# A change to a kernel

A Trainium2 kernel in raw Bass. Each change is traced through the code before it is run; then its result is given, and at the end why.

## The inputs

From the reference program:

~~~python
D_MODEL = 1024
BATCH = 1
SEQ = 256
DEPTH = 2
DEC_BATCH = 1
DEC_SEQ = 256
PAST_LEN = 128
N_MIXERS = 2
N_A_LAYERS = (DEPTH + 1) // 2
N_B_LAYERS = DEPTH // 2
N_HEADS = 4
HEAD_DIM = D_MODEL // N_HEADS
CHUNK = 128
N_GATE_COLS = 4 * N_HEADS
M_INIT = -1e30
HEAD_NORM_EPS = 1e-6
CONV_W = 3
N_EXPERTS = 16
N_GROUPS = 4
EXPERTS_PER_GROUP = N_EXPERTS // N_GROUPS
TOP_K = 2
D_EXPERT = 256
LN_EPS = 1e-5
ALPHA = (2.0 * DEPTH) ** 0.25
BETA = (8.0 * DEPTH) ** -0.25
kernel_name = "hybrid_mlstm_shortconv_grouped_moe_encoder"
F32 = jnp.float32
_drawn_inputs = setup_inputs
def setup_inputs(seed: int = 0) -> dict:
    key = jax.random.key(seed)
    ks = jax.random.split(key, 20)
    d = D_MODEL
    i_bias = _normal(ks[5], (N_A_LAYERS, 2, N_HEADS), 0.1)
    f_bias = jnp.linspace(3.0, 6.0, N_HEADS, dtype=F32)[None, None, :] + _normal(ks[6], (N_A_LAYERS, 2, N_HEADS), 0.1)
    b_gate = jnp.stack([i_bias, f_bias], axis=2).reshape(N_A_LAYERS, N_GATE_COLS)
    return {
        "x_prompt": _normal(ks[0], (BATCH, SEQ, d), 1.0),
        "x_sample": _normal(ks[1], (DEC_BATCH, DEC_SEQ, d), 1.0),
        "router_w": _normal(ks[2], (d, N_EXPERTS), d ** -0.5),
        "router_b": _normal(ks[3], (N_EXPERTS,), 0.01),
        "mlstm_w_in": _normal(ks[4], (N_A_LAYERS, d, 4 * d + N_GATE_COLS), d ** -0.5),
        "mlstm_b_gate": b_gate,
        "mlstm_norm_g": 1.0 + _normal(ks[7], (N_A_LAYERS, d), 0.02),
        "mlstm_w_out": _normal(ks[8], (N_A_LAYERS, d, d), BETA * d ** -0.5),
        "conv_w_in": _normal(ks[9], (N_B_LAYERS, d, 3 * d), d ** -0.5),
        "conv_w": _normal(ks[10], (N_B_LAYERS, CONV_W, d), CONV_W ** -0.5),
        "conv_w_out": _normal(ks[11], (N_B_LAYERS, d, d), BETA * d ** -0.5),
        "ln1_g": 1.0 + _normal(ks[12], (DEPTH, d), 0.02),
        "ln1_b": _normal(ks[13], (DEPTH, d), 0.02),
        "moe_w_gu": _normal(ks[14], (DEPTH, N_EXPERTS, d, 2 * D_EXPERT), d ** -0.5),
        "moe_w_down": _normal(ks[15], (DEPTH, N_EXPERTS, D_EXPERT, d), BETA * D_EXPERT ** -0.5),
        "ln2_g": 1.0 + _normal(ks[16], (DEPTH, d), 0.02),
        "ln2_b": _normal(ks[17], (DEPTH, d), 0.02),
    }
def setup_inputs(seed=0):
    import zlib
    import numpy as np
    out = dict(_drawn_inputs(seed))
    spreads = {}
    factors = {}
    for name, (base, spread) in spreads.items():
        noise = np.random.default_rng([zlib.crc32(name.encode()), seed]).standard_normal(out[name].shape)
        drawn = base * np.exp(spread * noise) if base else spread * noise
        out[name] = __import__('jax').numpy.asarray(drawn.astype(out[name].dtype))
    for name, factor in factors.items():
        out[name] = (out[name] * factor).astype(out[name].dtype)
    return out
~~~

## The kernel

This version passes the check below. Parts that the changes do not touch are left out, as marked.

~~~python
from contextlib import ExitStack
import concourse.bass as bass
from concourse import mybir
ALU = mybir.AluOpType
ACT = mybir.ActivationFunctionType
AX = mybir.AxisListType
F32 = mybir.dt.float32
F32R = mybir.dt.float32r
I32 = mybir.dt.int32
U32 = mybir.dt.uint32
P = 128
NO_ROW = 2048.0
NEG = -1e30
class Steps:
    def __init__(self, engine, sem):
        self.engine, self.sem, self.n, self.turn = engine, sem, 0, 0
# ... lines 17 to 19 left out
    def wait(self, but=0):
        self.engine.wait_ge(self.sem, self.turn + self.n - but)
    def loop(self, turn, per_turn):
        self.turn, self.before, self.per_turn = turn * per_turn, self.n, per_turn
    def end(self, turns):
        assert self.n - self.before == self.per_turn, (self.n - self.before, self.per_turn)
        self.turn, self.n = 0, self.before + turns * self.per_turn
def trunk(nc, x_prompt, x_sample, router_w, router_b, mlstm_w_in, mlstm_b_gate, mlstm_norm_g, mlstm_w_out,
          conv_w_in, conv_w, conv_w_out, ln1_g, ln1_b, moe_w_gu, moe_w_down, ln2_g, ln2_b,
          y_prompt, y_sample, PLACES=P):
    S = x_prompt.shape[1]
    D = x_prompt.shape[2]
    T = 2 * S
    NT = T // P
    KC = D // P
    E = moe_w_gu.shape[1]
# ... lines 36 to 43 left out
    UNIT = 2048
    CG = 512
# ... lines 46 to 48 left out
    SPLIT_CONV = MIX1_UNITS + 2 * E
    HL_CREDIT = 2
    BANK_CREDIT = 8
    RING1, RINGM, RING2 = 4, 12, 6
    phases = [(RING1, MIX1_UNITS), (RINGM, MOE_UNITS), (RING2, MIX2_UNITS), (RINGM, MOE_UNITS)]
    before = []
# ... lines 55 to 60 left out
    with ctx:
        def sb(name, shape, dt=F32):
            return ctx.enter_context(nc.sbuf_tensor(name, shape, dt))
        def sem(name):
            return ctx.enter_context(nc.semaphore(name))
# ... lines 66 to 70 left out
        ln_g = sb("ln_g", [P, D])
        ln_b = sb("ln_b", [P, D])
        temp = sb("temp", [P, 3072])
        ident = sb("ident", [P, P])
        pick_head = sb("pick_head", [NH, NH, P])
        mask_fw, mask_bw = ln_b[:, 0:S], ln_b[:, S:2 * S]
        earlier = sb("earlier", [P, P], F32R)
# ... lines 78 to 91 left out
        taps = sb("taps", [P, 3, KC])
# ... lines 93 to 96 left out
        stats = sb("stats", [P, NT, 2, 6])
        mean_var = sb("mean_var", [P, NT, 2])
# ... lines 99 to 121 left out
        ps = ctx.enter_context(nc.psum_tensor("ps", [P, 8, 512], F32))
        x_dram = [nc.dram_tensor(f"x_of_experts_{n}", (T, D), F32, kind="Internal").ap() for n in range(2)]
        y_dram = [nc.dram_tensor(f"expert_out_{n}", (2 * T, D), F32, kind="Internal").ap() for n in range(2)]
        def raw(slot):
            return arena[:, slot * UNIT:(slot + 1) * UNIT]
# ... lines 127 to 161 left out
            temp[:, 2816 + 16 * n:2832 + 16 * n] for n in range(8))
        r_tops = temp[:, 2944:3072].rearrange("p (k n) -> p k n", k=2)
        r_gated = temp[:, 2752:2784].rearrange("p (k n) -> p k n", k=2)
        r_rank = temp[:, 2560:2688].rearrange("p (k n) -> p k n", k=2)
# ... lines 166 to 172 stand in the diff
        u_T = words(7 * UNIT, 2048).rearrange("p (c t) -> p c t", c=4)
        conv_T = words(8 * UNIT, 2048).rearrange("p (c t) -> p c t", c=4)
        g_T = words(9 * UNIT, 4096).rearrange("p (c t) -> p c t", c=KC)
        late_xT = words(3 * UNIT, 1024).rearrange("p (c s) -> p c s", c=KC)
# ... lines 177 to 184 left out
        s_hl = sem("unit_multiplied")
        s_bank = sem("bank_summed")
        s_free = sem("bank_evacuated")
        s_tr = sem("tile_half_transposed")
        s_xth = sem("xt_hi_ready")
        s_xtl = sem("xt_lo_ready")
# ... lines 191 to 225 left out
        s_xr = sem("x_tile_ready")
        s_xr3 = sem("x_last_tile_ready")
        s_st_x = sem("x_stored")
        s_out = sem("output_stored")
# ... lines 230 to 235 stand in the diff
        s_rexp = sem("router_exps_ready")
        s_chosen = sem("experts_chosen")
        s_rank = sem("places_multiplied")
# ... lines 239 to 252 left out
        s_ht = sem("hidden_transposed_read")
        s_dn = sem("down_multiplied")
        s_ye = sem("expert_result_read")
# ... lines 256 to 262 stand in the diff
        s_glx = sem("g_lo_ready")
        s_dve = sem("vector_steps")
        s_pool = sem("gpsimd_steps")
# ... lines 266 to 269 left out
        def raw_count(phase, u, turn=0):
            ring = phases[phase][0]
            return (turn + (before[phase][u % ring] + u // ring + 1)) * 16
        def wait_bank(eng, group, unit, c):
            if c < 3:
                eng.wait_ge(s_bank, group * 3 + (c + 1))
            else:
                eng.wait_ge(s_hl, unit + (HL_CREDIT + 1))
        def wait_x(eng, call, t):
            if t < NT - 1:
                eng.wait_ge(s_xr, (NT - 1) * call + t + 1)
            else:
                eng.wait_ge(s_xr3, call + 1)
        block = ctx.enter_context(nc.Block())
        @block.sync
        def _(sp):
# ... lines 286 to 288 left out
            def load(slot, src, k):
                sp.dma_start(raw(slot).rearrange("p (k n) -> p k n", k=k), src).then_inc(s_raw[slot], 16)
            w_in, w_out, cw_in, cw_out = mlstm_w_in[0], mlstm_w_out[0], conv_w_in[0], conv_w_out[0]
            for t in range(NT):
                sp.dma_start(x_in[:, t, :], x_tiles[t]).then_inc(s_x[t], 16)
                if t == 0:
                    sp.dma_start(gate_w[:, :, :], w_in[:, 4 * D:4 * D + 16].rearrange("(k p) n -> p k n", p=P)
                                 ).then_inc(s_par, 16)
                    sp.dma_start(gate_b[:, :], mlstm_b_gate.rearrange("o n -> n o")).then_inc(s_par, 16)
            u = 0
            for half in range(2):
                for part in range(4):
                    for kh in range(2):
                        if u >= RING1:
                            sp.wait_ge(s_lo, u - RING1 + 1)
                        load(u % RING1, rows4(w_in, 4 * kh, part * D + half * CG), 4)
                        u += 1
            for half in range(2):
                for kh in range(2):
                    sp.wait_ge(s_lo, u - RING1 + 1)
# ... lines 309 to 316 left out
            def expert_loads(layer, turn, first):
# ... lines 318 to 321 left out
                for j, k in (in_turn if first else later):
                    e = turn * 4 + j
                    u = 3 * j + k
                    if first and u in (9, 10):
                        if u == 9:
                            stores(2 * layer, tiles(x_dram[layer]), zn, s_st_x)
                            sp.wait_ge(s_st_x, 64 * (layer + 1))
                            sp.wait_ge(s_gat[0], 16 * (E // 2) * layer + 16)
                    elif first and layer == 0:
                        if u < RING1:
                            sp.wait_ge(s_lo, MIX1_UNITS - RING1 + 1 + u)
                        else:
                            sp.wait_ge(s_tr, 16)
                    elif first:
                        if u < RING2:
                            last = max(v for v in range(MIX2_UNITS) if v % RING2 == u)
                            sp.wait_ge(s_lo, SPLIT_CONV + last + 1)
                        else:
                            sp.wait_ge(s_glx, KC)
                    elif k < 2:
                        sp.wait_ge(s_lo, turn * 8 + (split_phase - 8 + 2 * j + k + 1))
                    else:
                        sp.wait_ge(s_dn, turn * 4 + (16 * layer - 4 + j + 1))
# ... lines 345 to 349 left out
            def late_loads(layer):
                L = late[layer]
                sp.wait_ge(s_routed, 1 + layer)
                n = sp.value_load(most[0:1, 0:1], min_val=0, max_val=T)
                with sp.If(n > PLACES):
                    sp.wait_ge(s_lo, SPLIT0[layer] + 2 * E)
                    sp.wait_ge(s_dn, 16 * layer + E)
                    for r in range(1, ROUNDS):
                        with sp.Fori(0, E) as e:
                            sp.wait_ge(L["free"], e + ((r - 1) * E + 1))
# ... lines 360 to 364 left out
                            sp.dma_start(raw(2).rearrange("p (k n) -> p k n", k=2),
                                         dn.rearrange("(k p) n -> p k n", p=P)).then_inc(L["w"], 16)
                    sp.wait_ge(L["free"], E * (ROUNDS - 1) + 1)
                    sp.wait_ge(L["sca"], 16 * E * (ROUNDS - 1))
            def come_back(layer):
                sp.wait_ge(s_st_x, 64 * (layer + 1))
                sp.wait_ge(s_lo, SPLIT0[layer] + 2 * E)
                sp.dma_start(x_back, x_dram[layer].rearrange("(t p) d -> p t d", p=P)).then_inc(s_xb, 16)
# ... lines 373 to 380 stand in the diff
            late_loads(0)
            order = [(cw_in, part * D + half * CG) for half in range(2) for part in (1, 2, 0)]
            order += [(cw_out, half * CG) for half in range(2)]
            def conv_load(u):
                w, c0 = order[u // 2]
                load(u % RING2, rows4(w, 4 * (u % 2), c0), 4)
            for u in range(RING2):
                if u % 3 < 2:
                    sp.wait_ge(s_lo, SPLIT0[0] + 2 * (12 + u // 3) + u % 3 + 1)
                else:
                    sp.wait_ge(s_dn, 12 + u // 3 + 1)
                conv_load(u)
            come_back(0)
            for u in range(RING2, MIX2_UNITS):
                sp.wait_ge(s_lo, SPLIT_CONV + u - RING2 + 1)
# ... lines 396 to 402 left out
            sp.wait_ge(s_out, 64)
        @block.tensor
        def _(pe):
# ... lines 406 to 409 left out
            def transpose_halves(stage, source, ready):
                for t in range(NT):
                    ready(t)
                    if stage == 0 and t == 2:
                        pe.wait_ge(s_nrow, 32)
                        pe.transpose(ps[:, 7, 0:4 * KC], norm_rows, ident[0:4 * KC, 0:4 * KC]).then_inc(s_nct, 1)
                    if stage == 0 and t == 3:
                        pe.wait_ge(s_ncol, 1)
                    for half in range(2):
                        if stage == 1 and half == 1:
                            pe.wait_ge(s_hb, 8)
                        for c in range(4):
                            f0 = (4 * half + c) * P
# ... lines 423 to 425 left out
            def unit_features(s, kh, bank0, before_bank, count):
                for c in range(4):
                    before_bank(c)
                    for k in range(4):
                        w = slice(k * CG + c * P, k * CG + (c + 1) * P)
                        x = 4 * kh + k
                        ins = products(ps[:, bank0 + c, :],
                                       [(w_hi[:, s, w], xt_hi[:, x, :]), (w_hi[:, s, w], xt_lo[:, x, :]),
                                        (w_lo[:, s, w], xt_hi[:, x, :])],
                                       kh == 0 and k == 0, kh == 1 and k == 3)
                    if c == 3:
                        ins.then_inc(s_hl, 1)
                    elif count:
                        ins.then_inc(s_bank, 1)
            def unit_tokens(s, kh, bank0, before_bank, count):
                for t in range(NT):
# ... lines 442 to 450 left out
                    if t == 3:
                        ins.then_inc(s_hl, 1)
                    elif count:
# ... lines 454 to 458 left out
                                    (w_l[:, k, :], xt_hi[:, k, tok])], k == 0, k == KC - 1)
                return ins
            def spin(n, bank):
# ... lines 462 to 467 stand in the diff
            transpose_halves(0, x_in, lambda t: pe.wait_ge(s_x[t], 16))
            pe.wait_ge(s_small, 2)
            pe.wait_ge(s_xtl, 8)
            small_times(gate_w_hi, gate_w_lo, slice(0, T)).then_inc(s_gmm, 1)
            pe.wait_ge(s_gb, 1)
            for kind in range(4):
                ins = pe.matmul(ps[0:NH, 4 + kind, :], ident[0:16, kind * NH:(kind + 1) * NH], gates_T,
# ... lines 475 to 484 left out
            with pe.Fori(0, 2) as half:
                for g in range(4):
                    for kh in range(2):
# ... lines 488 to 492 left out
                        else:
                            wait = nothing
                        (unit_features if g < 2 else unit_tokens)(kh, kh, 4 * (g % 2), wait, kh == 1)
# ... lines 496 to 548 left out
            def out_projection(layer, first_unit, first_bank, chunks_ready=0):
# ... lines 550 to 562 left out
                def raw_T(t, half):
                    pe.wait_ge(s_sum, 2 * NT * layer + (t + 1 if half == 0 else NT + t + 1))
                    for c in range(4):
                        f0 = (4 * half + c) * P
# ... lines 567 to 706 left out
            def late_experts(layer):
# ... lines 708 to 710 left out
                with pe.If(n > PLACES):
                    pe.wait_ge(s_ye, E * layer + E)
                    pe.nop().then_inc(L["free"], 1)
                    for r in range(1, ROUNDS):
# ... lines 715 to 720 left out
                        with pe.Fori(0, E) as e:
# ... lines 722 to 740 left out
                            for half in range(2):
                                for k in range(2):
                                    ins = pe.matmul(ps[:, 5 + half, :], h_T[:, 0, k, :],
                                                    raw(2)[:, k * D + half * CG:k * D + (half + 1) * CG],
# ... lines 745 to 747 left out
                            pe.nop().then_inc(L["free"], 1)
            router(0)
            experts(0)
# ... lines 751 to 762 stand in the diff
                tok = slice(b * S, (b + 1) * S)
                for c in chunks:
                    for k in range(4):
                        w = slice(k * CG + c * P, k * CG + (c + 1) * P)
# ... lines 767 to 771 left out
                    if b == 1 and c == 3:
                        ins.then_inc(s_hl, 1)
                    elif b == 1 and kh == 1:
# ... lines 775 to 786 stand in the diff
            conv_T(2)
            pe.wait_ge(s_lo, SPLIT_CONV + 2)
            request_features(1, 0, range(2))
            conv_T(3)
            request_features(1, 0, range(2, 4))
            pe.wait_ge(s_xtl, 24)
            request_features(0, 1, range(4))
            request_features(1, 1, range(4))
            for half in range(2):
                for g in range(3):
                    for kh in range(2):
                        if half == 0 and g == 0:
# ... lines 799 to 813 stand in the diff
                act.wait_ge(s_raw[slot], loaded)
                act.wait_ge(s_hl, n + 1)
                act.activation(w_hi[:, parity, :], raw(slot), ACT.Copy).then_inc(s_hi, 1)
            def halves_hi(stage, tiles=range(NT)):
# ... lines 818 to 824 stand in the diff
            def root(call, t):
                act.wait_ge(s_stat, NT * call + t + 1)
                act.activation(std[:, t:t + 1], mean_var[:, t, 1:2], ACT.Sqrt, bias=eps_ln[:, :]).then_inc(s_std, 1)
# ... lines 828 to 849 left out
            act.activation(gate_w_hi[:, :, :], gate_w[:, :, :], ACT.Copy).then_inc(s_act, 1)
# ... lines 851 to 856 left out
            with act.Fori(0, 2) as half:
                for g in range(4):
# ... lines 859 to 861 left out
                    for c in range(4):
                        wait_bank(act, half * 4 + g, half * 8 + (2 * g + 1), c)
                        bank = ps[:, 4 * (g % 2) + c, :]
                        if g == 0:
                            dst = qT[:, bass.ds(half * 4 + c, 1), :].rearrange("p o t -> p (o t)")
                            act.activation(dst, bank, ACT.Copy).then_inc(s_free, 1)
                        elif g == 1:
                            dst = kT[:, bass.ds(half * 4 + c, 1), :].rearrange("p o t -> p (o t)")
                            act.activation(dst, bank, ACT.Copy, scale=HD ** -0.5).then_inc(s_free, 1)
                        elif g == 2:
                            act.activation(v_ext[:, c, bass.ds(half * 2, 2), 0:HD],
                                           bank.rearrange("p (h d) -> p h d", h=2), ACT.Copy).then_inc(s_free, 1)
# ... lines 874 to 903 left out
            def experts(layer):
# ... lines 905 to 917 left out
                def result_read(e, j):
# ... lines 919 to 923 left out
                    act.activation(ye[:, j % 2, :], ps[:, 5:7, :].rearrange("p b n -> p (b n)"), ACT.Copy,
                                   scale=gate_slot[:, e:e + 1]).then_inc(s_ye, 1)
# ... lines 926 to 945 left out
            def late_experts(layer):
# ... lines 947 to 949 left out
                with act.If(n > PLACES):
                    act.wait_ge(s_sca[0], 16 * (E // 2) * (layer + 1))
                    for r in range(1, ROUNDS):
                        with act.Fori(0, E) as e:
                            n = e + ((r - 1) * E + 1)
                            act.wait_ge(L["tr"], n)
                            act.activation(late_xT.rearrange("p c s -> p (c s)"),
                                           ps[:, 0:2, :].rearrange("p b n -> p (b n)"), ACT.Copy).then_inc(L["xt"], 1)
# ... lines 958 to 960 left out
                            act.activation(h_T[:, 0].rearrange("p k s -> p (k s)"), ps[:, 4, 0:2 * P], ACT.Copy
                                           ).then_inc(L["ht"], 1)
                            act.wait_ge(L["dn"], n)
                            act.activation(ye[:, 0, :], ps[:, 5:7, :].rearrange("p b n -> p (b n)"), ACT.Copy,
                                           scale=gate_cur[:, 0:1]).then_inc(L["ye"], 1)
                            act.wait_ge(L["sca"], n * 16)
            def scale_residual(call):
                act.wait_ge(s_xb, 16 * (call // 2 + 1))
                for t in range(NT):
# ... lines 970 to 1000 stand in the diff
            late_experts(1)
            scale_residual(3)
            for t in range(NT):
                root(3, t)
        @block.vector
        def _(dve):
            step_done = Steps(dve, s_dve)
            def do(ins):
                step_done(ins)
                step_done.wait()
            def unit_lo(n, slot, parity):
                dve.wait_ge(s_hi, n + 1)
                dve.tensor_tensor(w_lo[:, parity, :], raw(slot), w_hi[:, parity, :].bitcast(F32), ALU.subtract
                                  ).then_inc(s_lo, 1)
            def half_lo(stage, t):
# ... lines 1016 to 1030 stand in the diff
                def scale_and_shift(t):
                    dve.wait_ge(s_std, 4 * call + t + 1)
# ... lines 1033 to 1040 stand in the diff
                stat(0)
# ... lines 1042 to 1051 stand in the diff
                if call == 1:
                    half_lo(3, 2)
                    half_lo(3, 3)
            dve.engine_nop().then_inc(s_hl, HL_CREDIT)
            dve.engine_nop().then_inc(s_free, BANK_CREDIT)
            dve.engine_nop().then_inc(s_hev, 4)
# ... lines 1058 to 1071 left out
            dve.tensor_scalar(gates_T, ps[0:16, 0, :], gate_b[:, :], None, ALU.add).then_inc(s_gb, 1)
# ... lines 1073 to 1089 left out
            dve.tensor_tensor(rout_const[:, :, :], spread[:, 2:4, :],
                              rout_b[:, :].unsqueeze(1).to_broadcast([P, 2, E]), ALU.add).then_inc(s_rc, 1)
# ... lines 1092 to 1199 left out
            def mixer_norm(layer, group, unit, slots):
                call = 2 * layer
                def summed(t, half):
                    wait_bank(dve, group + half, unit + 2 * half + 1, t)
# ... lines 1204 to 1206 left out
                    dve.scalar_tensor_tensor(out=part, in0=part, scalar=ALPHA, in1=ps[:, 4 * half + t, :],
                                             op0=ALU.mult, op1=ALU.add).then_inc(s_sum, 1)
                    dve.wait_ge(s_sum, 2 * NT * layer + NT * half + t + 1)
                    step_done(dve.bn_stats(stats[:, t, half, :], part))
                def centred(t):
# ... lines 1212 to 1214 left out
                    if t == 0:
                        dve.wait_ge(s_lnp, 16 + 32 * (call + 1))
                    dve.wait_ge(s_stat, NT * call + t + 1)
                    step_done(dve.scalar_tensor_tensor(out=zn[:, t, :], in0=z[:, t, :], scalar=mean_var[:, t, 0:1],
                                                       in1=ln_g[:, :], op0=ALU.subtract, op1=ALU.mult))
                    dve.wait_ge(s_std, NT * call + t + 1)
# ... lines 1221 to 1237 left out
                do(dve.tensor_tensor(per_token(r_log), ps[:, 0:NT, 0:E], wide(rstd[:, :], E), ALU.mult))
                do(dve.tensor_tensor(per_token(r_log), per_token(r_log),
                                     rout_const[:, layer, :].unsqueeze(1).to_broadcast([P, NT, E]), ALU.add))
                do(dve.tensor_reduce(r_one[:, :], per_token(r_log), AX.X, ALU.max))
# ... lines 1242 to 1253 stand in the diff
                in_order = group_first[:, :].unsqueeze(1).to_broadcast([P, NT * NG, GE])
                dve.wait_ge(s_rexp, layer + 1)
                g = groups(r_prob)
                step_done(dve.tensor_tensor(r_big, g[:, :, 0:2], g[:, :, 2:4], ALU.max))
# ... lines 1258 to 1382 left out
            def late_experts(layer):
# ... lines 1384 to 1386 left out
                with dve.If(n > PLACES):
                    dve.wait_ge(s_ye, E * layer + E)
                    dve.wait_ge(s_sca[0], 16 * (E // 2) * (layer + 1))
                    dve.wait_ge(s_sca[1], 16 * (E // 2) * (layer + 1))
                    for r in range(1, ROUNDS):
# ... lines 1392 to 1396 left out
                        dve.tensor_scalar(rows_of[:, :, :], ps[:, 7, 0:2 * E].rearrange("p (e c) -> p e c", c=2),
                                          NO_ROW, None, ALU.add).then_inc(L["tab"], 1)
                        dve.tensor_reduce(gate_slot[:, :], ps[:, 7, 2 * E:4 * E].rearrange("p (e c) -> p e c", c=2),
                                          AX.X, ALU.add).then_inc(L["tab"], 1)
                        dve.wait_ge(L["tab"], 2 * r)
                        with dve.Fori(0, E) as e:
                            n = e + ((r - 1) * E + 1)
                            dve.tensor_copy(gate_cur[:, :], gate_slot[:, bass.ds(e, 1)])
                            dve.tensor_copy(rows_cur[:, :, :], rows_of[:, bass.ds(e, 1), :]).then_inc(L["ix"], 1)
                            dve.wait_ge(L["silu"], n)
                            dve.tensor_tensor(h_tok[:, 0, :], ps[:, 2, FE:2 * FE], silu_g[:, 0, :], ALU.mult
# ... lines 1408 to 1412 left out
            late_experts(0)
            dve.wait_ge(s_cwt, 1)
            dve.tensor_copy(taps[:, :, :].rearrange("p w c -> p (w c)"), ps[:, 0, 0:3 * KC]).then_inc(s_taps, 1)
# ... lines 1416 to 1463 stand in the diff
            last_token, last_result = pool.to_reg(T - 1), pool.to_reg(2 * T - 1)
            x_tiles = [x_prompt[0, 0:P, :], x_prompt[0, P:S, :], x_sample[0, 0:P, :], x_sample[0, P:S, :]]
            def spread(row):
                return row.rearrange("(o n) -> o n", o=1).to_broadcast([P, D])
            done(pool.memset(ident[:, :], 0.0))
            done.wait()
            pool.affine_select(out=ident[:, :], in_=ident[:, :], compare_op=ALU.not_equal, fill=1.0, base=0,
# ... lines 1471 to 1477 left out
            pool.dma_start(ln_g[:, :], spread(mlstm_norm_g[0])).then_inc(s_lnp, 16)
# ... lines 1479 to 1510 left out
            pool.engine_nop().then_inc(s_const, 1)
# ... lines 1512 to 1524 left out
            def experts(layer):
                source, target = x_dram[layer], y_dram[layer]
# ... lines 1527 to 1536 left out
                def scatter(e, j):
                    pool.wait_ge(s_ye, e + (c0 + 1))
# ... lines 1539 to 1543 left out
                pool.engine_nop().then_inc(s_gi, 1)
# ... lines 1545 to 1560 left out
                with pool.If(n > PLACES):
                    for r in range(1, ROUNDS):
                        with pool.Fori(0, E) as e:
# ... lines 1564 to 1566 left out
                            pool.indirect_dma_start(out=xg[:, 0, :], out_offset=None, in_=source,
                                                    in_offset=bass.IndirectOffsetOnAxis(rows_cur[:, 0, 0:1], 0),
                                                    bounds_check=limit, oob_is_err=False).then_inc(L["gat"], 16)
                            pool.wait_ge(L["ye"], n)
                            pool.reg_add(limit, one_less[1], 1)
                            pool.indirect_dma_start(out=target,
                                                    out_offset=bass.IndirectOffsetOnAxis(rows_cur[:, 0, 1:2], 0),
# ... lines 1574 to 1584 stand in the diff
            for t in range(NT):
# ... lines 1586 to 1597 stand in the diff
def kernel(**inputs):
    import numpy as np
    import concourse.bacc as bacc
    from concourse.bass_utils import run_bass_kernel_spmd
# ... lines 1602 to 1613 left out
~~~

## The check

Each version is built for the chip and then run in the instruction-level simulator with its race detector on. The run must end, and the outputs must be finite and agree with the reference within bounds. A version can fail by a data race, a semaphore race, a deadlock, NaN or inf, wrong values, a read of memory that it has not written, or a refusal by the build. The simulator fills memory that was never written with NaN and refuses most reads of bytes that still belong to an earlier tile. The race detector takes semaphore waits and drains, with what follows from them, as order. Queue order serves between TensorE's matmuls and transposes, except in the row-tile case below; on another engine it does not order a compute instruction's write after an earlier compute instruction's read, whatever the distance. It also counts as data races, when nothing orders them, two engines on one PSUM bank and 32-partition quadrant, reads included; two matmuls from different row tiles of one tiling mode into one bank and quadrant; and two Pool instructions in which different Q7 cores both read or both write the same 16 partitions, the cores being counted from each operand's start partition. A wait on an engine's compute instruction covers its earlier compute instructions. Most reads of SBUF or PSUM bytes last written under another tensor's name are refused, padding included.

## Change 1, to the kernel above

~~~diff
--- before.py
+++ after.py
@@ -166,7 +166,7 @@
         norm_rows = temp[0:4 * KC, 2688:2816]
         rout_gb = temp[:, 0:512].rearrange("p (n c e) -> p n c e", n=4, c=KC)
         conv_rows = temp[0:3 * KC, 2560:2688]
-        y_back = [raw(slot)[:, 0:D] for slot in (6, 7, 8, 11)]
+        y_back = [raw(slot).rearrange("p (k d) -> p k d", k=2) for slot in (6, 7, 8, 11)]
         x_back = words(9 * UNIT, 4096).rearrange("p (t d) -> p t d", t=NT)
         zn = x_back
         c_T = words(6 * UNIT, 2048).rearrange("p (c t) -> p c t", c=4)
@@ -230,6 +230,7 @@
         s_xb = sem("expert_residual_loaded")
         s_yb = [[sem(f"result{k}_loaded{t}") for k in range(2)] for t in range(NT)]
         s_ax = sem("residual_scaled")
+        s_ysum = sem("results_summed")
         s_lg = sem("logits_multiplied")
         s_za = sem("router_tile_half_read")
         s_rlog = sem("logits_shifted")
@@ -256,7 +257,6 @@
         s_sca = [sem(f"scattered{b}") for b in range(2)]
         s_cev = sem("c_read")
         s_hev = sem("h_or_b_read")
-        s_conv = sem("convolved_ready")
         s_cwt = sem("taps_transposed")
         s_taps = sem("taps_ready")
         s_ghx = sem("g_hi_ready")
@@ -373,8 +373,9 @@
                 for b in range(2):
                     sp.wait_ge(s_sca[b], 16 * (E // 2) * (layer + 1))
                 for t in range(NT):
-                    row = T + t * P
-                    sp.dma_start(y_back[t], y_dram[layer][row:row + P, :]).then_inc(s_yb[t][1], 16)
+                    for k in range(2):
+                        row = k * T + t * P
+                        sp.dma_start(y_back[t][:, k, :], y_dram[layer][row:row + P, :]).then_inc(s_yb[t][k], 16)
             expert_loads(0, 0, True)
             for turn in range(1, 4):
                 expert_loads(0, turn, False)
@@ -462,6 +463,19 @@
                 for _ in range(n):
                     pe.matmul(ps[:, bank, :], ident[:, :], ident[:, :].unsqueeze(1).to_broadcast([P, 4, P]),
                               start=True, stop=True)
+            def summed_halves(t, source, first, last):
+                for half in range(2):
+                    ins = pe.matmul(ps[:, 2 * t + half, :], ident[:, :], source[:, half * CG:(half + 1) * CG],
+                                    start=first, stop=last)
+                return ins
+            def residual_in_bank(layer, t):
+                pe.wait_ge(s_ax, NT * layer + t + 1)
+                summed_halves(t, x_back[:, t, :], True, False)
+            def results_in_bank(layer, t):
+                for k in range(2):
+                    pe.wait_ge(s_yb[t][k], 16 * (layer + 1))
+                    ins = summed_halves(t, y_back[t][:, k, :], False, k == 1)
+                ins.then_inc(s_ysum, 1)
             nothing = lambda c: None
             pe.wait_ge(s_const, 1)
             spin(2, 7)
@@ -751,12 +765,10 @@
             late_experts(0)
             def conv_T(t):
                 wait_x(pe, 1, t)
-                if t >= 2:
-                    pe.wait_ge(s_xtl, 16 + 2 * (t - 2) + 2)
                 for half in range(2):
                     for c in range(4):
                         f0 = (4 * half + c) * P
-                        ins = pe.transpose(ps[:, 4 + 2 * (t % 2) + half, c * P:(c + 1) * P], z[:, t, f0:f0 + P],
+                        ins = pe.transpose(ps[:, 2 * t + half, c * P:(c + 1) * P], z[:, t, f0:f0 + P],
                                            ident[:, :])
                     ins.then_inc(s_tr, 1)
             def request_features(kh, b, chunks):
@@ -775,12 +787,16 @@
                         ins.then_inc(s_bank, 1)
             pe.wait_ge(s_cwl, 16)
             pe.transpose(ps[:, 0, 0:3 * KC], conv_rows[:, :], ident[0:3 * KC, 0:3 * KC]).then_inc(s_cwt, 1)
-            spin(18, 7)
+            pe.wait_ge(s_taps, 1)
+            pe.wait_ge(s_ye, E)
+            for t in range(1, NT):
+                residual_in_bank(0, t)
+            spin(4, 0)
+            results_in_bank(0, 1)
+            results_in_bank(0, 2)
             conv_T(0)
-            spin(1, 3)
             conv_T(1)
-            spin(4, 3)
-            pe.wait_ge(s_taps, 1)
+            results_in_bank(0, 3)
             pe.wait_ge(s_xtl, 20)
             pe.wait_ge(s_lo, SPLIT_CONV + 1)
             request_features(0, 0, range(4))
@@ -799,15 +815,21 @@
                             continue
                         pe.wait_ge(s_lo, half * 6 + (SPLIT_CONV + 2 * g + kh + 1))
                         wait = nothing
-                        if kh == 0 and g == 0:
-                            wait = lambda c: pe.wait_ge(s_hev, half * 8 + (c + 1))
+                        if kh == 0 and half == 1 and g < 2:
+                            wait = lambda c, g=g: pe.wait_ge(s_hev, 4 + 4 * g + (c + 1))
                         if kh == 0 and g == 2:
                             wait = lambda c: pe.wait_ge(s_cev, half * 4 + (c + 1))
-                        unit_features(kh, kh, 4 * (g % 2), wait, kh == 1)
-            out_projection(1, SPLIT_CONV + 12, nothing, KC)
+                        unit_features(kh, kh, 4 * ((3 * half + g) % 2), wait, kh == 1)
+            out_projection(1, SPLIT_CONV + 12, lambda t: pe.wait_ge(s_hev, 12 + t + 1), KC)
             router(1)
             experts(1)
             late_experts(1)
+            pe.wait_ge(s_ye, 2 * E)
+            for t in range(1, NT):
+                residual_in_bank(1, t)
+            spin(4, 0)
+            for t in range(1, NT):
+                results_in_bank(1, t)
         @block.scalar
         def _(act):
             def unit_hi(n, slot, loaded, parity):
@@ -818,7 +840,7 @@
                 for t in tiles:
                     for half in range(2):
                         act.wait_ge(s_tr, 8 * stage + 2 * t + half + 1)
-                        bank = 4 * half + t if stage < 3 else 4 + 2 * (t % 2) + half
+                        bank = 4 * half + t if stage < 3 else 2 * t + half
                         act.activation(xt_hi[:, 4 * half:4 * half + 4, t * P:(t + 1) * P],
                                        ps[:, bank, :].rearrange("p (c s) -> p c s", c=4),
                                        ACT.Copy).then_inc(s_xth, 1)
@@ -970,31 +992,38 @@
                     act.activation(x_back[:, t, :], x_back[:, t, :], ACT.Copy, scale=ALPHA).then_inc(s_ax, 1)
             experts(0)
             late_experts(0)
+            scale_residual(1)
             unit_hi(SPLIT_CONV, 0, raw_count(2, 0), 0)
             unit_hi(SPLIT_CONV + 1, 1, raw_count(2, 1), 1)
-            scale_residual(1)
-            root(1, 0)
-            root(1, 1)
-            halves_hi(3, (0,))
-            root(1, 2)
-            halves_hi(3, (1,))
-            root(1, 3)
+            for t in range(NT):
+                root(1, t)
+                if t == 1:
+                    halves_hi(3, (0, 1))
             halves_hi(3, (2, 3))
-            with act.Fori(0, 2) as half:
-                for g in range(3):
-                    for kh in range(2):
-                        u = 2 * g + kh + 2
-                        if u < 8:
-                            unit_hi(half * 6 + (SPLIT_CONV + u), u % RING2, raw_count(2, u, half), kh)
-                    if g == 0:
-                        for c in range(4):
-                            wait_bank(act, half * 3 + 10, half * 6 + (SPLIT_CONV + 1), c)
-                            act.activation(c_T[:, c, :], ps[:, c, :], ACT.Copy).then_inc(s_cev, 1)
-            for c in range(KC):
-                act.wait_ge(s_conv, 4 * (c // 4 + 1))
-                act.wait_ge(s_hl, SPLIT_CONV + 12 + HL_CREDIT)
+            def conv_hi(u):
+                unit_hi(SPLIT_CONV + u, u % RING2, raw_count(2, u), u % 2)
+            def g_hi(c):
                 act.activation(xt_hi[:, c, :], g_T[:, c, :], ACT.Copy).then_inc(s_ghx, 1)
-            for n in (14, 15):
+            for half in range(2):
+                conv_hi(6 * half + 2)
+                conv_hi(6 * half + 3)
+                for c in range(4):
+                    wait_bank(act, half * 3 + 10, half * 6 + (SPLIT_CONV + 1), c)
+                    act.activation(c_T[:, c, :], ps[:, 4 * half + c, :], ACT.Copy).then_inc(s_cev, 1)
+                conv_hi(6 * half + 4)
+                conv_hi(6 * half + 5)
+                conv_hi(6 * half + 6)
+                if half == 0:
+                    conv_hi(7)
+            act.wait_ge(s_hev, 12)
+            act.wait_ge(s_hl, SPLIT_CONV + 11 + HL_CREDIT)
+            for c in range(4):
+                g_hi(c)
+            act.wait_ge(s_hl, SPLIT_CONV + 12 + HL_CREDIT)
+            for c in range(4, KC):
+                act.wait_ge(s_hev, 16 + c - 3)
+                g_hi(c)
+            for n in (13, 14, 15):
                 unit_hi(SPLIT_CONV + n, n % RING2, raw_count(2, n), n % 2)
             mixer_norm(1)
             experts(1)
@@ -1016,15 +1045,29 @@
                 for half in range(2):
                     dve.wait_ge(s_xth, 8 * min(stage, 2) + 2 * t + half + 1)
                     hb = xt_hi[:, 4 * half:4 * half + 4, t * P:(t + 1) * P]
-                    bank = 4 * half + t if stage < 3 else 4 + 2 * (t % 2) + half
+                    bank = 4 * half + t if stage < 3 else 2 * t + half
                     dve.tensor_tensor(xt_lo[:, 4 * half:4 * half + 4, t * P:(t + 1) * P],
                                       ps[:, bank, :].rearrange("p (c s) -> p c s", c=4),
                                       hb.bitcast(F32), ALU.subtract).then_inc(s_xtl, 1)
-            def expert_norm(call, sum_tile):
+            def expert_norm(call):
+                layer = call // 2
+                def halves(a):
+                    return a.rearrange("p (b n) -> p b n", b=2)
+                def first_sum():
+                    dve.wait_ge(s_yb[0][0], 16 * (layer + 1))
+                    dve.wait_ge(s_ax, NT * layer + 1)
+                    do(dve.tensor_tensor(z[:, 0, :], y_back[0][:, 0, :], x_back[:, 0, :], ALU.add))
+                    dve.wait_ge(s_yb[0][1], 16 * (layer + 1))
+                    do(dve.tensor_tensor(z[:, 0, :], y_back[0][:, 1, :], z[:, 0, :], ALU.add))
+                def total(t):
+                    return halves(z[:, 0, :]) if t == 0 else ps[:, 2 * t:2 * t + 2, :]
                 def stat(t):
-                    sum_tile(t)
+                    if t == 0:
+                        first_sum()
+                    else:
+                        dve.wait_ge(s_ysum, (NT - 1) * layer + t)
                     for hf in range(2):
-                        step_done(dve.bn_stats(stats[:, t, hf, :], z[:, t, hf * CG:(hf + 1) * CG]))
+                        step_done(dve.bn_stats(stats[:, t, hf, :], total(t)[:, hf, :]))
                     step_done.wait()
                     dve.bn_aggr(mean_var[:, t, :], stats[:, t, :, :].rearrange("p a b -> p (a b)")
                                 ).then_inc(s_stat, 1)
@@ -1033,8 +1076,8 @@
                     step_done(dve.reciprocal(rstd[:, t:t + 1], std[:, t:t + 1]))
                     if t == 0:
                         dve.wait_ge(s_lnp, 16 + 32 * (call + 1))
-                    do(dve.scalar_tensor_tensor(out=z[:, t, :], in0=z[:, t, :], scalar=mean_var[:, t, 0:1],
-                                                in1=ln_g[:, :], op0=ALU.subtract, op1=ALU.mult))
+                    do(dve.scalar_tensor_tensor(out=halves(z[:, t, :]), in0=total(t), scalar=mean_var[:, t, 0:1],
+                                                in1=halves(ln_g[:, :]), op0=ALU.subtract, op1=ALU.mult))
                     dve.scalar_tensor_tensor(out=z[:, t, :], in0=z[:, t, :], scalar=rstd[:, t:t + 1],
                                              in1=ln_b[:, :], op0=ALU.mult, op1=ALU.add
                                              ).then_inc(s_xr if t < NT - 1 else s_xr3, 1)
@@ -1042,10 +1085,10 @@
                 stat(1)
                 scale_and_shift(0)
                 scale_and_shift(1)
-                stat(2)
                 if call == 1:
                     half_lo(3, 0)
                     half_lo(3, 1)
+                stat(2)
                 stat(3)
                 scale_and_shift(2)
                 scale_and_shift(3)
@@ -1242,12 +1285,6 @@
                 dve.tensor_tensor(per_token(r_log), per_token(r_log), wide(r_one[:, :], E), ALU.subtract
                                   ).then_inc(s_rlog, 1)
                 scaled(NT - 1)
-            def expert_sum(call):
-                def f(t):
-                    for k in range(2):
-                        dve.wait_ge(s_yb[t][k], 16 * (call // 2 + 1))
-                    do(dve.tensor_tensor(z[:, t, :], y_back[t], x_back[:, t, :], ALU.add))
-                return f
             def choose(layer):
                 wide = lambda a, n: a.unsqueeze(2).to_broadcast(list(a.shape) + [n])
                 groups = lambda a: a.rearrange("p (g e) -> p g e", e=GE)
@@ -1416,48 +1453,51 @@
             dve.wait_ge(s_taps, 1)
             unit_lo(SPLIT_CONV, 0, 0)
             unit_lo(SPLIT_CONV + 1, 1, 1)
-            expert_norm(1, expert_sum(1))
-            per_half = 4 * 3
-            with dve.Fori(0, 2) as half:
-                step_done.loop(half, per_half)
-                for g in range(3):
-                    for kh in range(2):
-                        u = 2 * g + kh + 2
-                        unit_lo(half * 6 + (SPLIT_CONV + u), u % RING2, kh)
-                    for c in range(4):
-                        if g == 1:
-                            wait_bank(dve, half * 3 + 11, half * 6 + (SPLIT_CONV + 3), c)
-                            dve.wait_ge(s_cev, half * 4 + (c + 1))
-                            dve.tensor_tensor(u_T[:, c, :], ps[:, 4 + c, :], c_T[:, c, :], ALU.mult
-                                              ).then_inc(s_hev, 1)
-                        elif g == 2:
-                            wait_bank(dve, half * 3 + 12, half * 6 + (SPLIT_CONV + 5), c)
-                            dst = g_T[:, bass.ds(half * 4 + c, 1), :].rearrange("p o t -> p (o t)")
-                            dve.tensor_tensor(dst, ps[:, c, :], conv_T[:, c, :], ALU.mult).then_inc(s_hev, 1)
-                    if g == 1:
-                        dve.wait_ge(s_hev, half * 8 + 8)
-                        for c in range(4):
-                            tap = lambda w: taps[:, w, bass.ds(half * 4 + c, 1)]
-                            u2 = u_T[:, c, :].rearrange("p (b t) -> p b t", b=2)
-                            o2 = conv_T[:, c, :].rearrange("p (b t) -> p b t", b=2)
-                            do(dve.tensor_scalar(o2, u2, tap(1), None, ALU.mult))
-                            do(dve.scalar_tensor_tensor(out=o2[:, :, 1:S], in0=u2[:, :, 0:S - 1], scalar=tap(0),
-                                                        in1=o2[:, :, 1:S], op0=ALU.mult, op1=ALU.add))
-                            do(dve.scalar_tensor_tensor(out=o2[:, :, 0:S - 1], in0=u2[:, :, 1:S], scalar=tap(2),
-                                                        in1=o2[:, :, 0:S - 1], op0=ALU.mult, op1=ALU.add))
-                    if g == 2:
-                        dve.wait_ge(s_hev, half * 8 + 12)
-                        dve.engine_nop().then_inc(s_conv, 4)
-                step_done.end(2)
-            for c in range(KC):
+            expert_norm(1)
+            def conv_lo(u):
+                unit_lo(SPLIT_CONV + u, u % RING2, u % 2)
+            def g_lo(c):
                 dve.wait_ge(s_ghx, c + 1)
                 dve.tensor_tensor(xt_lo[:, c, :], g_T[:, c, :], xt_hi[:, c, :].bitcast(F32), ALU.subtract
                                   ).then_inc(s_glx, 1)
+            for half in range(2):
+                group = half * 3 + 10
+                for u in range(2, 6):
+                    conv_lo(6 * half + u)
+                for c in range(4):
+                    wait_bank(dve, group + 1, half * 6 + (SPLIT_CONV + 3), c)
+                    dve.wait_ge(s_cev, half * 4 + (c + 1))
+                    dve.tensor_tensor(u_T[:, c, :], ps[:, 4 * (1 - half) + c, :], c_T[:, c, :], ALU.mult
+                                      ).then_inc(s_hev, 1)
+                dve.wait_ge(s_hev, half * 8 + 8)
+                for c in range(4):
+                    tap = lambda w: taps[:, w, 4 * half + c:4 * half + c + 1]
+                    u2 = u_T[:, c, :].rearrange("p (b t) -> p b t", b=2)
+                    o2 = conv_T[:, c, :].rearrange("p (b t) -> p b t", b=2)
+                    do(dve.tensor_scalar(o2, u2, tap(1), None, ALU.mult))
+                    do(dve.scalar_tensor_tensor(out=o2[:, :, 1:S], in0=u2[:, :, 0:S - 1], scalar=tap(0),
+                                                in1=o2[:, :, 1:S], op0=ALU.mult, op1=ALU.add))
+                    do(dve.scalar_tensor_tensor(out=o2[:, :, 0:S - 1], in0=u2[:, :, 1:S], scalar=tap(2),
+                                                in1=o2[:, :, 0:S - 1], op0=ALU.mult, op1=ALU.add))
+                conv_lo(6 * half + 6)
+                if half == 1:
+                    for c in range(4):
+                        g_lo(c)
+                for c in range(4):
+                    wait_bank(dve, group + 2, half * 6 + (SPLIT_CONV + 5), c)
+                    dve.tensor_tensor(g_T[:, 4 * half + c, :], ps[:, 4 * half + c, :], conv_T[:, c, :], ALU.mult
+                                      ).then_inc(s_hev, 1)
+                dve.wait_ge(s_hev, half * 8 + 12)
+                if half == 0:
+                    conv_lo(7)
+            for c in range(4, KC):
+                g_lo(c)
+            conv_lo(13)
             mixer_norm(1, 16, SPLIT_CONV + 12, (14 % RING2, 15 % RING2))
             choose(1)
             experts(1)
             late_experts(1)
-            expert_norm(3, expert_sum(3))
+            expert_norm(3)
         @block.gpsimd
         def _(pool):
             done = Steps(pool, s_pool)
@@ -1574,11 +1614,6 @@
                                                     in_=ye[:, 0, :], in_offset=None,
                                                     bounds_check=limit, oob_is_err=False).then_inc(L["sca"], 16)
                             pool.wait_ge(L["sca"], n * 16)
-            def first_results(layer):
-                for t in range(NT):
-                    pool.wait_ge(s_ax, NT * layer + t + 1)
-                    pool.dma_start(x_back[:, t, :], y_dram[layer][t * P:(t + 1) * P, :], accum_op=ALU.add
-                                   ).then_inc(s_yb[t][0], 16)
             pool.wait_ge(s_e, 8)
             norm_weights(0, ln1_g[0], ln1_b[0])
             pool.wait_ge(s_mb, 8)
@@ -1586,12 +1621,10 @@
                 pool.dma_start(z[:, t, :], x_tiles[t]).then_inc(s_res[t], 16)
             norm_end(0)
             experts(0)
-            first_results(0)
             norm_end(1)
             norm_weights(2, ln1_g[1], ln1_b[1])
             norm_end(2)
             experts(1)
-            first_results(1)
             norm_end(3)
 _INS = ["x_prompt", "x_sample", "router_w", "router_b", "mlstm_w_in", "mlstm_b_gate", "mlstm_norm_g", "mlstm_w_out",
         "conv_w_in", "conv_w", "conv_w_out", "ln1_g", "ln1_b", "moe_w_gu", "moe_w_down", "ln2_g", "ln2_b"]
~~~

### Trace

1. Hunks in order.
 - `y_back` becomes [P, 2, 1024] over slots 6, 7, 8, 11.
 - `s_ysum` comes, `s_conv` goes.
 - `come_back` loads both results of each tile with SP.
 - PE gains `summed_halves`, `residual_in_bank`, `results_in_bank`.
 - `conv_T` moves to banks 2t+half and drops an `s_xtl` wait.
 - The conv groups alternate banks by `(3 * half + g) % 2`. `out_projection` gets an `s_hev` wait. PE gains a tail for layer 1.
 - ACT: `scale_residual(1)` moves first, the conv loop is unrolled, and `g_hi` is split in two parts.
 - DVE: `expert_norm` takes tile 0 from SBUF and tiles 1-3 from PSUM. The conv loop is unrolled with `g_lo` inside. `expert_sum` is gone.
 - Pool: `first_results` is gone.

2. Are the second halves of slots 8 and 11 free when SP writes them? In a ring of 12, units 3j+2 put down weights in 2, 5, 8, 11, which PE reads. SP first waits `s_sca[b]` for both buffers. Each scatter follows `s_ye`, and a result read follows its down product. Slots 6 and 7 hold split weights, covered by `s_lo, SPLIT0[layer] + 2 * E`. The late rounds print `raw(2)` and `late_xT` in slot 3, outside the new ranges. Slot width is 2048 words, so 2 x 1024 fits exactly.

3. Which `y_dram` rows arrive? k=0 gives t*P, k=1 gives T+t*P, the rows the old pool DMA and old SP DMA took. Each `s_yb[t][k]` gains 16 per layer, and the waits ask 16*(layer+1). All scatters are complete through `s_sca`, and the late ones through `L["sca"]` in `late_loads`.

4. Operand legality of the new matmuls: `ident` is F32 [P,P], and the moving operand is 512 columns of F32 into one bank. `raw(2)` and `ye` paths already treat arena words as F32. The identity gives a plain copy per partition. The residual has start=True; both results have start=False. By the Trainium skill's PSUM page a start clears the whole bank's bits, so does anything start in banks 2-7 between? `spin(4, 0)` is bank 0. `conv_T(0)` takes banks 0 and 1. `conv_T(1)` takes 2 and 3 after tile 1 is finished. `results_in_bank(0, 3)` then adds into 6 and 7, whose bits still stand. No partial sum is lost.

5. Are banks 2-7 free of readers at `residual_in_bank(0, 1)`? `pe.wait_ge(s_ye, E)` covers ACT's last read of banks 5:7 and, through the down product, the hidden reads before it. On the late path, ACT's read is before `scale_residual(1)` on ACT, so `s_ax` covers it. Bank 0 held taps; `pe.wait_ge(s_taps, 1)` precedes the spin.

6. DVE, call 1. `stat(0)` sums two results with waits on both `s_yb[0]` and `s_ax` 1, each through `do`. `stat(1)` waits `s_ysum` 1, `stat(2)` 2, `stat(3)` 3; layer 1 waits 4, 5, 6, and the tail loop supplies three more. The statistics and the `scalar_tensor_tensor` each take one PSUM tensor, the latter spanning two banks as `ps[:, 5:7, :]` does elsewhere. `conv_T(t)` overwrites banks 2t, 2t+1 only after `wait_x(pe, 1, t)`, raised by a later DVE instruction than those reads.

7. Can the new order stall? ACT: roots 0 and 1, hi of tiles 0 and 1, then roots 2 and 3. DVE: stats 0 and 1, shifts 0 and 1, lo 0 and 1, then stat 2. PE: results 1 and 2, `conv_T(0)`, `conv_T(1)`, results 3, then `s_xtl` 20. DVE lo 0 needs `s_xth` 17, from `s_tr` 25, from `conv_T(0)`, which needs only shift 0. Stat 2 needs `s_ysum` 2, issued before. Before this, `unit_lo(SPLIT_CONV)` needs ACT's scaling, which needs `s_xb`; SP's waits right before that load ask `s_st_x`, which SP has already passed, and units of the experts. No cycle.

8. Conv banks. PE: half 0 gives 0, 4, 0; half 1 gives 4, 0, 4. ACT reads `4 * half + c`: 0, then 4. The u product reads `4 * (1 - half) + c`: 4, then 0. The g product reads `4 * half + c`: 0, then 4. All agree. Free waits:
 - group 0 needs `s_xtl` 20 for banks 0-3.
 - half 0 g=1 needs banks 4-7, covered by `s_xtl` 24.
 - half 0 g=2 waits `s_cev` c+1.
 - half 1 g=0 waits `s_hev` 5..8, credit 4 plus u reads of banks 4-7.
 - half 1 g=1 waits 9..12, the g reads of banks 0-3.
 - half 1 g=2 waits `s_cev` 5..8.
 - `out_projection` waits 13..16, the u reads of half 1 in banks 0-3.

 Its second group uses banks 4-7, read by g products 17..20. The lines that consume `chunks_ready` are left out; the products need all eight `g_lo` chunks, and the last of these follow all those reads.

9. Unit order through half 1. DVE splits 8-11, ACT hi 8, 9, evacuation, 10, 11, 12. Hi 10 asks unit 8 done, hi 11 unit 9, hi 12 unit 10. Unit 8 needs `s_hev` 9..12, already given in half 0. Unit 10 needs `s_cev` 5..8, from the evacuation before hi 10. In half 0, hi 7 asks unit 5, whose lo comes in the first DVE block. Hi and lo 13 come after the g chunks and ask unit 11. `s_hi` and `s_lo` stay in unit order, and `raw_count(2, u)` at 6+u equals the old count with turn 1.

10. May `g_hi(0..3)` overwrite `xt_hi` before unit 11 finishes? `s_hl, SPLIT_CONV + 11 + HL_CREDIT` means units up to 10 are done. Unit 11 has kh=1 and reads chunks 4-7. Chunks 4-7 are written after the +12 wait, with `s_hev` 17..20 for their source. `g_lo(0..3)` sits before the half 1 g product on DVE; it needs ACT's first four, which need only unit 10 and `s_hev` 12. Closed both for data and for progress.

11. Overlays in the arena. `c_T` covers `y_back[0]`, read by DVE in `first_sum`; ACT writes it after PE's group 10, itself after `s_xr`. `u_T` and `conv_T` cover `y_back[1]` and `[2]`, read by PE before the groups DVE awaits. `g_T` covers `x_back`, likewise. `c_T` of half 1 overwrites what the u product read: the bank wait of group 13 follows PE's waits on `s_hev` 5..8. `conv_T` of half 1 is rewritten after `dve.wait_ge(s_hev, half * 8 + 12)`. `u_T` was read under `do`.

12. Removed waits. `s_conv` was signalled and awaited only in replaced lines as printed. `step_done.loop` and `end` go together, and the straight count continues. Pool's remaining `norm_end(1)` has its body left out; nothing printed ties it to `first_results`. Semaphore count is unchanged.

13. Layer 1 tail: `s_ye` 2E, `s_ax` 6..8, `s_yb` 32. ACT scales before the roots of call 3, and DVE tile 0 waits `s_ax` 5. Banks are free for the reasons in step 5.

14. Weighing: no fault was found. The riskiest new access is `g_hi(0..3)` writing `xt_hi` while unit 11 runs, closed by `act.wait_ge(s_hl, SPLIT_CONV + 11 + HL_CREDIT)` with unit 11 confined to chunks 4-7. What remains is unseen `out_projection` and `norm_end` bodies. The forecast is a pass.

Verdict before the run: it passes the check (chance of passing: 85 in 100).

### Result

The version passed the check. It also gave the right result on a Trainium2 chip.

## Why change 1 passed

A near version failed with a data race:

~~~text
PsumBankConflict: PSUM bank conflict (core 0): Activation READ(ps) and the earlier PE WRITE(ps) both use PSUM bank 0, partitions 0-31, and nothing orders them: the earlier instruction is PE instruction #1916 and engine Activation is only synchronized with PE instructions through #1902.
Prior Instruction I-2649 :  PE Matmult out=[dt.float32@ps_set:[[4096, 128], [1, 512]]] in=[dt.float32@ident_set:[[128, 128], [0, 4], [1, 128]], dt.float32@ident_set:[[128, 128], [1, 128]]] start_tensor_calc=True stop_tensor_calc=True tile_size=(128, 128) tile_position=(0, 0) 
[cut]
~~~

From that version to this one:

~~~diff
--- before.py
+++ after.py
@@ -793,9 +793,9 @@
                 residual_in_bank(0, t)
             spin(4, 0)
-            for t in range(1, NT):
-                results_in_bank(0, t)
+            results_in_bank(0, 1)
+            results_in_bank(0, 2)
             conv_T(0)
             conv_T(1)
-            spin(2, 0)
+            results_in_bank(0, 3)
             pe.wait_ge(s_xtl, 20)
             pe.wait_ge(s_lo, SPLIT_CONV + 1)
~~~

The fragile place is PSUM bank 0 after `conv_T(0)`. Those transposes fill banks 0 and 1. ACT reads them in `halves_hi(3, (0, 1))`, and DVE reads them in `half_lo(3, 0)`. Until both are done, PE may write nothing there.

In this version `spin(4, 0)` stands before `conv_T(0)`, so ACT's wait on `s_tr` covers it. After `conv_T(1)` PE runs `results_in_bank(0, 3)`, which writes only banks 6 and 7. The next bank 0 write is `request_features(0, 0, range(4))`. It stands behind `pe.wait_ge(s_xtl, 20)`, and DVE raises `s_xtl` only after waiting for ACT's `s_xth`.

The near version had `spin(2, 0)` after `conv_T(1)` and ahead of that wait. Its message names a PE matmul with `ident` broadcast [0, 4], the form of `spin`, in bank 0. It says ACT is synchronized with PE only through #1902, before #1916. The ACT read is likely that of `halves_hi` on tile 0, since the message prints no operand for it.

The rule is in the message, and the Trainium skill's PSUM page agrees: two engines on one bank and quadrant need an order. The page reports the overlap as a hardware error on trn2. The near version on a chip: not run.

The trace in hindsight. The forecast was right. Step 8 decided it with "group 0 needs `s_xtl` 20 for banks 0-3". Together with step 4, which places `spin(4, 0)` in bank 0, `conv_T(1)` in 2 and 3 and the tile 3 results in 6 and 7, this leaves no PE write in banks 0 and 1 between `conv_T(0)` and that wait. The trace did not ask about that window in so many words.

Step 8 rested in part on the left-out body of `out_projection`, and step 12 on that of `norm_end`. The pass settles both doubts for the check, and the correct chip result agrees with it.

To carry over. When filler or accumulating matmuls are moved among transposes, list every PE write to a bank between its fill and the wait that shows all its readers are done, filler matmuls whose result nobody reads included.
